# A change to a kernel

A Trainium2 kernel in raw Bass. Each change is traced through the code before it is run; then its result is given, and at the end why.

## The inputs

From the reference program:

~~~python
D_MODEL = 1024
BATCH = 1
SEQ = 1024
DEPTH = 1
MIX_WIDTH = D_MODEL // 2
HG_KEY_DIM = 128
HG_HEADS = MIX_WIDTH // HG_KEY_DIM
HG_VAL_DIM = MIX_WIDTH // HG_HEADS
HG_KEY_WIDTH = HG_HEADS * HG_KEY_DIM
HG_WIDTH = HG_HEADS * HG_VAL_DIM
HG_CHUNK = 64
DIFF_HEAD_DIM = 64
DIFF_HEADS = MIX_WIDTH // (2 * DIFF_HEAD_DIM)
DIFF_QK_WIDTH = DIFF_HEADS * 2 * DIFF_HEAD_DIM
DIFF_V_WIDTH = DIFF_HEADS * 2 * DIFF_HEAD_DIM
Q_BLOCK = 128
IN_WIDTH = 2 * HG_KEY_WIDTH + 2 * HG_WIDTH + 2 * DIFF_QK_WIDTH + 2 * DIFF_V_WIDTH + 2 * D_MODEL
RMS_EPS = 1e-6
kernel_name = "hybrid_hgrn2_diffattn_gated_block"
_drawn_inputs = setup_inputs
def setup_inputs(seed: int = 0) -> dict:
    key = jax.random.key(seed)
    ks = jax.random.split(key, 20)
    f32 = jnp.float32
    n = lambda k, shape, s: jax.random.normal(k, shape, f32) * s
    return {
        "x": n(ks[0], (BATCH, SEQ, D_MODEL), 1.0),
        "c": n(ks[1], (BATCH, D_MODEL), 1.0),
        "w_ada": n(ks[2], (DEPTH, D_MODEL, 3 * D_MODEL), D_MODEL ** -0.5),
        "b_ada": n(ks[3], (DEPTH, 3 * D_MODEL), 0.01),
        "g_pre": 1.0 + n(ks[4], (DEPTH, D_MODEL), 0.02),
        "g_post": 1.0 + n(ks[5], (DEPTH, D_MODEL), 0.02),
        "w_in": n(ks[6], (DEPTH, D_MODEL, IN_WIDTH), D_MODEL ** -0.5),
        "lb_logits": n(ks[7], (DEPTH + 1, HG_KEY_WIDTH), 0.5),
        "hg_norm_gain": 1.0 + n(ks[8], (DEPTH, HG_WIDTH), 0.02),
        "lambda_q1": n(ks[9], (DEPTH, DIFF_HEAD_DIM), 0.1),
        "lambda_k1": n(ks[10], (DEPTH, DIFF_HEAD_DIM), 0.1),
        "lambda_q2": n(ks[11], (DEPTH, DIFF_HEAD_DIM), 0.1),
        "lambda_k2": n(ks[12], (DEPTH, DIFF_HEAD_DIM), 0.1),
        "diff_norm_gain": 1.0 + n(ks[13], (DEPTH, DIFF_V_WIDTH), 0.02),
        "w_branch_a": n(ks[14], (DEPTH, HG_WIDTH, D_MODEL), HG_WIDTH ** -0.5),
        "w_branch_b": n(ks[15], (DEPTH, DIFF_V_WIDTH, D_MODEL), DIFF_V_WIDTH ** -0.5),
        "w_out": n(ks[16], (DEPTH, D_MODEL, D_MODEL), D_MODEL ** -0.5),
    }
def setup_inputs(seed=0):
    import zlib
    import numpy as np
    out = dict(_drawn_inputs(seed))
    spreads = {}
    factors = {'b_ada': 3.826,
     'g_pre': 3.243,
     'g_post': 13.595,
     'hg_norm_gain': 31.342,
     'lambda_q1': 27.691,
     'lambda_k1': 41.558,
     'lambda_k2': 37.352,
     'diff_norm_gain': 38.007,
     'lambda_q2': 8.0}
    for name, (base, spread) in spreads.items():
        noise = np.random.default_rng([zlib.crc32(name.encode()), seed]).standard_normal(out[name].shape)
        drawn = base * np.exp(spread * noise) if base else spread * noise
        out[name] = __import__('jax').numpy.asarray(drawn.astype(out[name].dtype))
    for name, factor in factors.items():
        out[name] = (out[name] * factor).astype(out[name].dtype)
    return out
~~~

## The kernel

This version passes the check below. Parts that the changes do not touch are left out, as marked.

~~~python
from contextlib import ExitStack
import numpy as np
import concourse.bass as bass
from concourse import mybir
ALU = mybir.AluOpType
ACT = mybir.ActivationFunctionType
AX_X = mybir.AxisListType.X
F32 = mybir.dt.float32
F32R = mybir.dt.float32r
I32 = mybir.dt.int32
P = 128
D = 1024
S = 1024
KT = D // P
NT = S // P
HALF = 512
HEADS = 4
MIX = 512
LEVELS = [1, 2, 4, 8, 16, 32, 64]
EPS = 1e-6
LAM_INIT = 0.8 - 0.6 * 1.0
NEG = -1e30
BIG = 2.0 ** 64
DOWN = 2.0 ** -8
UP = 2.0 ** 16
RS = 2.0 ** -12
OVER = P / (RS * 2.0 ** 128)
RS_HALF = 2.0 ** -6
SCRATCH = 1024
BASE = {"q": 0, "f": 512, "i": 1024, "hg": 1536, "dq": 2048, "dk": 2560, "dv": 3072, "dg": 3584,
        "ma": 4096, "mb": 5120}
PAIRS = [("f", "q"), ("i", "hg"), ("dv", "dq"), ("dk", "dg")]
GROUPS = 4 * (HEADS + 2)
PROD = 7
STEPS = GROUPS * PROD
ROUND = 4 * PROD
M1, M2, M6, M5, M7, M3, M4 = range(PROD)
COPIED = (M1, M6, M5, M4)
ADDED = (M2, M7, M3)
def tile_of(g, j):
    r, pair = divmod(g, 4)
    if r < HEADS:
        return PAIRS[pair][j], r
    return ("ma" if r == HEADS else "mb"), 2 * pair + j
def at_product(r, kind_pair, x):
    return PROD * (4 * r + kind_pair) + x
def use(n):
    return n - 6
def slot(v):
    return v % 4 if v < 8 else (v - 8) % 3
def ring_at(v):
    return v - 3 if v < 11 else v - 2
def high_on_act(g):
    return g >= 2
def act_highs(v):
    return v - use(2 * PROD)
def pool_highs(v):
    return v
def act_reads(n):
    return sum((m % PROD) in COPIED for m in range(n + 1))
def dve_reads(n):
    return sum((m % PROD) in ADDED for m in range(2 * PROD, n + 1))
SLOTS = 2 * STEPS
ROUND_SLOTS = 2 * ROUND
ROWS = [7, 6, 5, 4, 3, 2, 1, 0]
QK_AT = [2, 7, 12, 17, 22, 27, 32, 36]
EXP_AT = [4, 9, 14, 19, 24, 29, 34, 37]
COMB_AT = [6, 11, 16, 21, 26, 31, 35, 39]
TR_AT = [(8, 9), (13, 14), (18, 19), (23, 24), (28,), (33,), (37,), (41,)]
PV_AT = [11, 16, 21, 26, 30, 35, 39, 43]
DVT_AT = (0, 3)
SSB_AT = (34, 49)
CLIPB_AT, SQB_AT, OVERB_AT, ROOTB_AT, FINB_AT = (30, 47), (31, 48), (42, 51), (45, 54), (46, 55)
GATEB_AT, MULB_AT = (10, 13), (11, 14)
F_AT = (10, 13)
LEV_AT = [18, 23, 28, 32, 37, 41, 45, 48]
VT_AT, KT_AT, ST_AT, O_AT, SSA_AT = (21, 26), (50, 51), (53, 54), (56, 57), (61, 63)
CLIPA_AT, SQA_AT, OVERA_AT, ROOTA_AT, FINA_AT = (58, 59), (59, 60), (63, 70), (73, 73), (75, 76)
GATEA_AT, MULA_AT = (25, 28), (26, 29)
GATEA_0, MULA_0 = (30, 33), (31, 34)
SUM_HIGH_AT = {16: M6, 20: M5, 24: M7, 28: M4}
SUM_LOW_AT = {17: M6, 21: M5, 26: M7, 30: M4}
EVICT_AT = {19: (2, 0), 23: (2, 1), 27: (3, 0), 29: (3, 1)}
PIECES = [(0, 2), (2, 4), (4, 8)]
def units(m):
    out = []
    for h in range(HEADS):
        s = m - ROUND_SLOTS * (h + 1)
        for name, at in (("dvt", DVT_AT), ("ssb", SSB_AT)):
            out += [(name, h, z) for z in range(2) if s == at[z]]
        for p, i in enumerate(ROWS):
            if s == PV_AT[p]:
                out.append(("pv", h, i))
            if s == QK_AT[p]:
                out.append(("qk", h, i))
            out += [("tr", h, 2 * i + half) for half, at in enumerate(TR_AT[p]) if s == at]
    for h in range(HEADS):
        s = m - ROUND_SLOTS * h
        if s in LEV_AT:
            out.append(("lev", h, LEV_AT.index(s)))
        for name, at in (("vt", VT_AT), ("kt", KT_AT), ("st", ST_AT), ("o", O_AT), ("ssa", SSA_AT)):
            out += [(name, h, z) for z in range(2) if s == at[z]]
    return out
def attention(m, at):
    return [(h, z) for h in range(HEADS) for z in range(len(at)) if m == ROUND_SLOTS * (h + 1) + at[z]]
def recurrence(m, at, first=None):
    return [(h, z) for h in range(HEADS) for z in range(len(at))
            if m == ROUND_SLOTS * h + (first if first and h == 0 else at)[z]]
ORDER = [u for m in range(SLOTS) for u in units(m)]
AT = {u: n for n, u in enumerate(ORDER)}
BANK_Y = {"ssa": "act", "pv": "act", "kt": "act", "o": "act", "lev": "dve", "st": "dve"}
BANK_X = {"tr": "act", "vt": "act", "dvt": "act", "ssb": "act"}
def row_no(h, i):
    return NT * h + NT - 1 - i
def before(u, names):
    return sum(x[0] in names for x in ORDER[:AT[u]])
def y_act(u):
    return before(u, [k for k, e in BANK_Y.items() if e == "act"])
def y_dve(u):
    return before(u, [k for k, e in BANK_Y.items() if e == "dve"])
def x_act(u):
    return before(u, list(BANK_X))
Y_ALL_ACT = sum(BANK_Y.get(u[0]) == "act" for u in ORDER)
Y_ALL_DVE = sum(BANK_Y.get(u[0]) == "dve" for u in ORDER)
X_ALL = sum(u[0] in BANK_X for u in ORDER)
def tr_count(rows):
    h, p = divmod(rows, NT)
    return 12 * h + p + min(p, 4)
def build(nc, x, c, w_ada, b_ada, g_pre, g_post, w_in, lb_logits, hg_norm_gain, lambda_q1, lambda_k1,
          lambda_q2, lambda_k2, diff_norm_gain, w_branch_a, w_branch_b, w_out, out):
    ctx = ExitStack()
    with ctx:
        BLOCK = 4096
        START = SCRATCH + 128
        def block_at(name, at, n=1, dt=F32, shape=None):
            return nc.alloc_sbuf_tensor_at(name, shape or [P, int(n * 1024)], dt, offset=START + int(at * BLOCK))
# ... lines 137 to 139 left out
        ADA_AT = [[8 + kk / 2 for kk in range(KT)], [12 + kk / 2 for kk in range(KT)],
                  [4 + kk for kk in range(KT)]]
        ada = [[block_at(f"ada{p}_{kk}", ADA_AT[p][kk], (b - a) / 4) for kk in range(KT)]
               for p, (a, b) in enumerate(PIECES)]
        acc = block_at("acc", 36, 2)
        sq_x = block_at("sq_x", 38)
        x_in = block_at("x_in", 20, 8)
# ... lines 147 to 178 left out
        Y_AT = [36, 38, 40, 41, 43, 37, 39, 42]
# ... lines 180 to 189 left out
        WO_RAW = [24, 25, 26, 27, 12, 13, 14, 15]
        WO_HI = [0, 1, 2, 3, 4, 5, 6, 7]
# ... lines 192 to 199 left out
        def small(name, n, dt=F32):
            t = nc.alloc_sbuf_tensor_at(name, [P, n], dt, offset=small_at[0])
            small_at[0] += 4 * ((n + 7) // 8 * 8)
            return t
        ident = small("ident", P)
        causal = small("causal", P)
        ones = small("ones", P)
# ... lines 207 to 209 left out
        def col(n):
            used[0] += n
            return cols[:, used[0] - n:used[0]]
        c_col, b_mod, b_gate = col(KT), col(2 * KT), col(KT)
        pre_col, post_col = col(KT), col(KT)
        gain_a, gain_b, lb_raw = col(HEADS), col(HEADS), col(2 * HEADS)
        VECS = used[0]
        vec_cols = cols[:, 0:VECS]
        c_sig, c_silu, gate_col = col(KT), col(KT), col(KT)
# ... lines 219 to 226 left out
        ss_o, r_o, t_o = col(NT), col(NT), col(1)
        assert used[0] <= 256
        o_dram = [nc.dram_tensor(f"o_kept{b}", [HEADS, P, S], F32).ap() for b in "ab"]
        pj = [ctx.enter_context(nc.psum_tensor(f"pj{n}", [P, HALF], F32)) for n in range(2)]
        sp = ctx.enter_context(nc.psum_tensor("sp", [P, 2, 1024], F32))
        bx = ctx.enter_context(nc.psum_tensor("bx", [P, HALF], F32))
        by = ctx.enter_context(nc.psum_tensor("by", [P, HALF], F32))
        def sem(name):
            return ctx.enter_context(nc.semaphore(name))
        s_small = sem("s_small")
        s_vect = sem("s_vect")
        s_vec = sem("s_vec")
        s_lam = sem("s_lam")
        s_xl = [sem(f"s_xl{n}") for n in range(NT)]
        s_ada = [[sem(f"s_ada{p}_{kk}") for kk in range(KT // 2)] for p in range(2)]
        s_const = sem("s_const")
        s_sigc = sem("s_sigc")
# ... lines 244 to 247 left out
        s_rsq = sem("s_rsq")
        s_xna, s_xnb = sem("s_xna"), sem("s_xnb")
        s_xtr = sem("s_xtr")
        s_xt = sem("s_xt")
        s_acc = sem("s_acc")
        s_modp = sem("s_modp")
        s_mod = sem("s_mod")
        s_lb = sem("s_lb")
        s_gain = sem("s_gain")
        s_dv = sem("s_dv")
        s_b, s_bh, s_bl = sem("s_b"), sem("s_bh"), sem("s_bl")
# ... lines 259 to 265 left out
        s_wlo = sem("s_wlo")
        s_first = sem("s_first")
        s_proj = sem("s_proj")
# ... lines 269 to 325 left out
        mod_bank = sp[:, 1, HALF:2 * HALF]
        first_banks = [[by[:, :], bx[:, :]], [pj[0][:, :], pj[1][:, :]],
                       [sp[:, 0, 0:HALF], sp[:, 0, HALF:2 * HALF]], [sp[:, 1, 0:HALF], mod_bank]]
        XT_BANKS = [0, 1, 2, 3, 4, 5, 6, 0, 4, 5, 6, 4, 5, 6, 4, 5]
        xt_bank = [[first_banks[j][th] for th in range(2) for j in range(4)][n] for n in XT_BANKS]
        def part(t, n):
            return t[:, n * HALF:(n + 1) * HALF]
        def home(g, j, half):
            name, n = tile_of(g, j)
            buf = {"f": f, "q": q, "i": stage, "hg": gate_a, "dq": dq, "dk": dk, "dv": stage, "dg": gate_b,
                   "ma": y[n % KT], "mb": sb[n % KT]}[name]
            return part(buf, half)
        def y_free(eng, e):
            eng.wait_ge(s_unit["o"], 2 * HEADS)
            if e == 4:
                eng.wait_ge(s_unit["dvt"], 2 * HEADS)
            elif e == 5:
                eng.wait_ge(s_unit["ssa"], 2 * HEADS)
            elif e in (3, 7):
                eng.wait_ge(s_oah, 2 * HEADS)
        @block.sync
        def _(sp_):
            def load_w(g):
                for m in range(4):
                    j, kh = divmod(m, 2)
                    name, n = tile_of(g, j)
                    base = BASE[name] + P * n
                    sp_.dma_start(w_raw[g % 2][m][:, :].rearrange("p (k n) -> p k n", k=4),
                                  w_in_v[:, 4 * kh:4 * kh + 4, base:base + P]).then_inc(s_wq[g % 2][m], 16)
            def load_wb(m):
                b, mm = divmod(m, KT)
                if m >= 2:
                    sp_.wait_ge(s_wblo, m - 1)
                src = (w_branch_a if b == 0 else w_branch_b)[0].rearrange("(k p) n -> p k n", p=P)
                sp_.dma_start(wb_raw[m % 2][:, :].rearrange("p (k n) -> p k n", k=HEADS),
                              src[:, :, mm * P:(mm + 1) * P]).then_inc(s_wb[m % 2], 16)
            def load_half(g, kh):
                for j in range(2):
                    name, n = tile_of(g, j)
                    base = BASE[name] + P * n
                    sp_.dma_start(w_raw[g][2 * j + kh][:, :].rearrange("p (k n) -> p k n", k=4),
                                  w_in_v[:, 4 * kh:4 * kh + 4, base:base + P]).then_inc(s_wq[g][2 * j + kh], 16)
            w_mod = w_ada[0, :, 0:2 * D].rearrange("k (z f) -> k z f", z=2)
            for half in range(2):
                for t in range(4 * half, 4 * half + 4):
                    sp_.dma_start(x_in[:, t * D:(t + 1) * D], x_v[t * P:(t + 1) * P, :]).then_inc(s_xl[t], 16)
                load_half(half, 0)
            for p, (a, b) in enumerate(PIECES):
                for kk in range(KT):
                    if p == 2 and kk == 0:
                        sp_.wait_ge(s_acc, KT)
                    sp_.dma_start(ada[p][kk][:, :].rearrange("p (z f) -> p z f", z=2),
                                  w_mod[kk * P:(kk + 1) * P, :, a * P:b * P]).then_inc(s_ada[p % 2][kk // 2], 16)
            for half in range(2):
                load_half(half, 1)
            for n, t in enumerate((lambda_q1, lambda_k1, lambda_q2, lambda_k2)):
                sp_.dma_start(lam_in[:, n, :], t.to_broadcast([P, 64])).then_inc(s_lam, 16)
            for g in range(2, GROUPS):
                sp_.wait_ge(s_wlo, 6 if g == 2 else use(PROD * (g - 1)))
                load_w(g)
                if g == 3:
                    sp_.wait_ge(s_bl, 16)
                    sp_.wait_ge(s_t4, 1)
                    sp_.wait_ge(s_t3, 1)
# ... lines 390 to 401 left out
            for b in range(2):
                sp_.wait_ge(s_kept[b], 16 * HEADS)
            sp_.wait_ge(s_wlo, use(PROD * (GROUPS - 1)))
            load_wb(0)
            load_wb(1)
            sp_.wait_ge(s_proj, use(STEPS - PROD + M1) + 1)
            for h in range(HEADS):
                sp_.dma_start(o_raw[0][h][:, :], o_dram[0][h]).then_inc(s_or[0], 16)
            sp_.wait_ge(s_proj, use(STEPS - PROD + M5) + 1)
            for h in range(HEADS):
                sp_.dma_start(o_raw[1][h][:, :], o_dram[1][h]).then_inc(s_or[1], 16)
            sp_.wait_ge(s_proj, use(STEPS - 1) + 1)
            for kk in range(4):
                sp_.dma_start(wo_raw[kk][:, :], w_out[0, kk * P:(kk + 1) * P, :]).then_inc(s_wo[kk], 16)
# ... lines 416 to 434 left out
        N_IDENT = 10 + 1
        N_CONST = 10 + 2 + 6 + 6
        @block.gpsimd
        def _(pool):
            def select(view, pattern, base, mult, fill, op=ALU.is_ge):
                pool.affine_select(out=view, in_=view, compare_op=op, fill=fill, base=base,
                                   pattern=pattern, channel_multiplier=mult).then_inc(s_const, 1)
                done[0] += 1
# ... lines 443 to 455 left out
            def combine(dst, a, b, op):
                if sums[0]:
                    pool.wait_ge(s_wsum, sums[0])
                pool.tensor_tensor(dst[:, :], a[:, :], b[:, :], op).then_inc(s_wsum, 1)
                sums[0] += 1
                pool.wait_ge(s_wsum, sums[0])
            def ring_free(v):
                if v >= 4:
                    pool.wait_ge(s_proj, ring_at(v))
            def high(v, raw):
                pool.tensor_copy(w_hi[slot(v)][:, :], raw[:, :]).then_inc(s_whi, 1)
            def low(v, g, raw):
                if high_on_act(g):
                    pool.wait_ge(s_whj, act_highs(v) + 1)
                else:
                    pool.wait_ge(s_whi, pool_highs(v) + 1)
                pool.tensor_tensor(w_lo[slot(v)][:, :], raw[:, :], w_hi[slot(v)][:, :].bitcast(F32),
                                   ALU.subtract).then_inc(s_wlo, 1)
            def split(v, g, raw):
                if not high_on_act(g):
                    high(v, raw)
                low(v, g, raw)
            def first_sum(g):
                for e in (0, 2):
                    pool.wait_ge(s_wq[g % 2][e], 16 * (g // 2 + 1))
                combine(w_raw[g % 2][2], w_raw[g % 2][0], w_raw[g % 2][2], ALU.subtract)
# ... lines 482 to 519 left out
            def wb_low(m):
                z = m % 2
                pool.wait_ge(s_wb[z], 16 * (m // 2 + 1))
                if m >= 2:
                    pool.wait_ge(s_unit["br"], 2 * (m - 1))
                else:
                    pool.wait_ge(s_kept[0], 16 * HEADS)
                pool.tensor_copy(wb_hi[z][:, :], wb_raw[z][:, :]).then_inc(s_wbhi, 1)
                pool.wait_ge(s_wbhi, m + 1)
                pool.tensor_tensor(wb_lo[z][:, :], wb_raw[z][:, :], wb_hi[z][:, :].bitcast(F32),
                                   ALU.subtract).then_inc(s_wblo, 1)
            def wo_low(kk):
                pool.wait_ge(s_wohi, kk + 1)
                pool.tensor_tensor(wo_lo[kk][:, :], wo_raw[kk][:, :], wo_hi[kk][:, :].bitcast(F32),
                                   ALU.subtract).then_inc(s_wolo, 1)
# ... lines 535 to 541 left out
        def _(pe):
            def unit(u):
# ... lines 544 to 632 left out
                last.then_inc(s_unit[name], 1)
            pe.wait_ge(s_const, N_IDENT)
            pe.wait_ge(s_small, 7 * 16)
            pe.transpose(mod_bank[:, 0:VECS], vec_rows[0:VECS, :], ident[0:VECS, 0:VECS]).then_inc(s_vect, 1)
            def x_block(n):
                half, kk = divmod(n, KT)
                if n == 0:
                    pe.wait_ge(s_xna, 4)
                elif n == KT:
                    pe.wait_ge(s_xnb, 4)
                if n == 7:
                    pe.wait_ge(s_xt, 1)
                elif n >= 8:
                    pe.wait_ge(s_xt, n - 3 if n < 11 else n - 2)
                for t in range(4):
                    last = pe.transpose(xt_bank[n][:, t * P:(t + 1) * P],
                                        x_in[:, (4 * half + t) * D + kk * P:(4 * half + t) * D + (kk + 1) * P], ident[:, :])
                last.then_inc(s_xtr, 1)
            def mod_columns(p):
                a, b = PIECES[p]
                pe.wait_ge(s_acc, KT * (p + 1))
                if p:
                    pe.wait_ge(s_mod, p)
                for z in range(2):
                    for e in range(a, b):
                        c0 = 2 * P * a + z * P * (b - a) + P * (e - a)
                        last = pe.matmul(mod_bank[:, KT * z + e:KT * z + e + 1], acc[:, c0:c0 + P], ones[:, 0:1],
                                         start=True, stop=True)
                last.then_inc(s_modp, 1)
            def first_product(j, kh, th, kk):
                ks = slice(kk * P, (kk + 1) * P)
                v = 4 * kh + j
                bank, wh, wl = first_banks[j][th], w_hi[slot(v)][:, ks], w_lo[slot(v)][:, ks]
                m = ((M1, M7), (M2, M3))[kh][th]
                first, last = kh == 0 and kk == 0, kh == 1 and kk == 3
                pe.matmul(bank, wh, part(b_hi[m], kk), start=first, stop=False, skip_group_check=True)
                pe.matmul(bank, wh, part(b_lo[m], kk), start=False, stop=False, skip_group_check=True)
                return pe.matmul(bank, wl, part(b_hi[m], kk), start=False, stop=last, skip_group_check=True)
            for n in range(KT):
                x_block(n)
            pe.wait_ge(s_const, N_CONST)
            pe.wait_ge(s_vec, 1)
            mod_columns(0)
            pe.wait_ge(s_xt, KT)
            for _ in range(2):
                pe.matmul(first_banks[3][0], ident[:, :], sc[:, 0:HALF], start=True, stop=True)
            for kk in range(4):
                pe.wait_ge(s_bl, kk + 1)
                for j in range(4):
                    if kk == 0:
                        pe.wait_ge(s_wlo, j + 1)
                    first_product(j, 0, 0, kk)
                if kk == 0:
                    mod_columns(1)
                elif kk < 3:
                    for n in range(4):
                        x_block(KT + 4 * (kk - 1) + n)
            mod_columns(2)
            pe.wait_ge(s_xt, 2 * KT)
            for j in range(4):
                if j == 3:
                    pe.wait_ge(s_mod, len(PIECES))
                for kk in range(4):
                    if j == 0:
                        pe.wait_ge(s_bl, 4 + kk + 1)
                    last = first_product(j, 0, 1, kk)
                last.then_inc(s_proj, 1)
            for j, th in ((0, 0), (1, 0), (0, 1), (1, 1)):
                pe.wait_ge(s_wlo, 5 + j)
                for kk in range(4):
                    if j == 0:
                        pe.wait_ge(s_bl, 8 + 4 * th + kk + 1)
                    last = first_product(j, 1, th, kk)
                last.then_inc(s_proj if th else s_first, 1)
            for n in range(16):
                if n < PROD * 2:
                    for u in units(2 * PROD + n):
                        unit(u)
                j, th, kk = 2 + n // 8, n // 4 % 2, n % 4
                if n % 8 == 0:
                    pe.wait_ge(s_wlo, 5 + j)
                last = first_product(j, 1, th, kk)
                if kk == 3:
                    last.then_inc(s_proj if th else s_first, 1)
            def product(n, half):
                g, m = divmod(n, PROD)
                v = use(n)
                if half == 0:
# ... lines 721 to 724 left out
                    else:
                        pe.wait_ge(s_pjd, dve_reads(n - 2))
                    pe.wait_ge(s_wlo, v + 1)
                    if g == 2 and m in (M6, M5, M7, M4):
                        pe.wait_ge(s_blo[m], 1)
# ... lines 730 to 736 left out
                if half == 1:
                    last.then_inc(s_proj, 1)
            for m in range(4 * PROD, SLOTS):
                if m == 53:
# ... lines 741 to 794 left out
        def _(act):
# ... lines 796 to 800 left out
            def square(t):
                act.wait_ge(s_xl[t], 16)
                if t:
                    act.wait_ge(s_ssx, t)
                act.activation(sq_x[:, :], x_in[:, t * D:(t + 1) * D], ACT.Square,
                               accum_out=ss_x[:, t:t + 1]).then_inc(s_ssx, 1)
            def root(half):
                act.wait_ge(s_rx, half + 1)
                r = r_x[:, 4 * half:4 * half + 4]
                act.activation(r, r, ACT.Sqrt, scale=RS_HALF * RS_HALF).then_inc(s_rsq, 1)
            def scale_x(t):
                x_t = x_in[:, t * D:(t + 1) * D]
                act.activation(x_t, x_t, ACT.Copy, scale=r_x[:, t:t + 1]).then_inc(s_xnb, 1)
            def x_out(n):
                half, kk = divmod(n, KT)
                act.wait_ge(s_xtr, n + 1)
                act.activation(part(xq[kk // 4][half], kk % 4), xt_bank[n], ACT.Copy).then_inc(s_xt, 1)
            HI_OF = ((M1, M7), (M2, M3))
            def affine(e):
                kh, th, kk = e // 8, e // 4 % 2, e % 4
                t = part(xq[kh][th], kk)
                act.wait_ge(s_xt, KT * th + 4 * kh + kk + 1)
                act.activation(t, t, ACT.Identity, scale=mod_s[:, 4 * kh + kk:4 * kh + kk + 1],
                               bias=mod_b[:, 4 * kh + kk:4 * kh + kk + 1]).then_inc(s_b, 1)
            def block_high(e):
                kh, th, kk = e // 8, e // 4 % 2, e % 4
                act.wait_ge(s_b, e + 1)
                act.activation(part(b_hi[HI_OF[kh][th]], kk), part(xq[kh][th], kk), ACT.Copy).then_inc(s_bh, 1)
            def blocks(e0, e1):
                affine(e0)
                for e in range(e0 + 1, e1):
                    affine(e)
                    block_high(e - 1)
                block_high(e1 - 1)
            square(0)
            square(1)
            act.wait_ge(s_vec, 1)
            act.activation(c_sig, c_col, ACT.Sigmoid).then_inc(s_sigc, 1)
            act.wait_ge(s_lb, 1)
            act.activation(lb, lb_diff, ACT.Sigmoid).then_inc(s_sigc, 1)
            act.activation(one_less_lb, lb_diff, ACT.Sigmoid, scale=-1.0).then_inc(s_sigc, 1)
            square(2)
            square(3)
            root(0)
            for t in range(4, NT):
                square(t)
            root(1)
            act.wait_ge(s_rsq, 2)
            for n in range(4):
                x_out(n)
            scale_x(4)
            x_out(4)
            x_out(5)
            scale_x(5)
            x_out(6)
            x_out(7)
            act.wait_ge(s_mod, 1)
            blocks(0, 2)
            scale_x(6)
            scale_x(7)
            act.wait_ge(s_mod, 2)
            blocks(2, 4)
            for n in range(KT, KT + 4):
                x_out(n)
            blocks(4, 5)
            for n in range(KT + 4, 2 * KT):
                x_out(n)
            blocks(5, 8)
            act.wait_ge(s_mod, 3)
            blocks(8, 16)
            def first_out(j, th):
                if th:
                    act.wait_ge(s_proj, 5 + j)
                else:
                    act.wait_ge(s_first, j + 1)
                act.activation(part((f, q, stage, gate_a)[j], th), first_banks[j][th], ACT.Copy).then_inc(s_pja, 1)
            def sum_high(m, raw):
                act.activation(b_hi[m][:, :], raw[:, :], ACT.Copy).then_inc(s_bhi[m], 1)
            def event(n):
                g, m = divmod(n, PROD)
                r = g // 4
                if m not in COPIED:
                    return
                act.wait_ge(s_proj, use(n) + 1)
                bank = pj[n % 2]
                if m == M1:
# ... lines 887 to 917 left out
            def gate_sig(gate, half):
                if gates[0]:
                    act.wait_ge(s_gm, gates[0])
                act.activation(sig[:, :], part(gate, half), ACT.Sigmoid).then_inc(s_gs, 1)
                gates[0] += 1
# ... lines 923 to 942 left out
            def merge_gate(g, m, j, half):
                if m == M4:
                    act.wait_ge(s_pja, act_reads(PROD * g + m))
                else:
                    act.wait_ge(s_pjd, dve_reads(PROD * g + m))
                act.activation(home(g, j, half), home(g, j, half), ACT.Sigmoid).then_inc(s_ms, 1)
# ... lines 949 to 1014 left out
            def o_high(b):
                act.wait_ge(s_or[b], 16 * HEADS)
                act.wait_ge(s_proj, use(STEPS - PROD + (M2 if b == 0 else M7)) + 1)
                for h in range(HEADS):
                    act.activation(o_hi[b][:, h * S:(h + 1) * S], o_raw[b][h][:, :], ACT.Copy).then_inc(s_ohi[b], 1)
# ... lines 1020 to 1093 left out
            def wo_high(kk):
                act.wait_ge(s_wo[kk], 16)
                if kk == 4:
                    act.wait_ge(s_unit["br"], 16)
                act.activation(wo_hi[kk][:, :], wo_raw[kk][:, :], ACT.Copy).then_inc(s_wohi, 1)
# ... lines 1099 to 1113 left out
            for t in range(NT):
# ... lines 1115 to 1118 left out
                act.wait_ge(s_ro, t + 1)
                act.activation(r_o[:, t:t + 1], r_o[:, t:t + 1], ACT.Sqrt).then_inc(s_rsqo, 1)
        @block.vector
        def _(dve):
            seq = [0]
            def then(ins):
                seq[0] += 1
                ins.then_inc(s_dv, 1)
                dve.wait_ge(s_dv, seq[0])
            dve.wait_ge(s_vect, 1)
            dve.tensor_copy(vec_cols, mod_bank[:, 0:VECS]).then_inc(s_vec, 1)
            dve.wait_ge(s_vec, 1)
            dve.tensor_tensor(lb_diff, lb_raw[:, 0:HEADS], lb_raw[:, HEADS:2 * HEADS], ALU.subtract).then_inc(s_lb, 1)
            dve.wait_ge(s_sigc, 1)
            then(dve.tensor_tensor(c_silu, c_col, c_sig, ALU.mult))
            dve.tensor_scalar(gain_a, gain_a, RS_HALF, None, ALU.mult)
            dve.tensor_scalar(gain_b, gain_b, (1.0 - LAM_INIT) * RS_HALF, None, ALU.mult).then_inc(s_gain, 1)
            def norm(half):
                dve.wait_ge(s_ssx, 4 * half + 4)
                ts = slice(4 * half, 4 * half + 4)
                then(dve.tensor_scalar(ss_x[:, ts], ss_x[:, ts], RS / D, EPS * RS, ALU.mult, ALU.add))
                dve.reciprocal(r_x[:, ts], ss_x[:, ts]).then_inc(s_rx, 1)
            def scale_x(t):
                x_t = x_in[:, t * D:(t + 1) * D]
                dve.tensor_scalar(x_t, x_t, r_x[:, t:t + 1], None, ALU.mult).then_inc(s_xna, 1)
            def add_ada(p, kk):
                a, b = PIECES[p]
                part_acc = acc[:, 2 * P * a:2 * P * b]
                if kk % 2 == 0:
                    dve.wait_ge(s_ada[p % 2][kk // 2], 64 if p == 2 else 32)
                if kk == 0:
                    dve.tensor_scalar(part_acc, ada[p][kk][:, :], c_silu[:, 0:1], None, ALU.mult).then_inc(s_acc, 1)
                else:
                    dve.wait_ge(s_acc, KT * p + kk)
                    dve.scalar_tensor_tensor(out=part_acc, in0=ada[p][kk][:, :], scalar=c_silu[:, kk:kk + 1], in1=part_acc,
                                             op0=ALU.mult, op1=ALU.add).then_inc(s_acc, 1)
            def mod_piece(p):
                a, b = PIECES[p]
                dve.wait_ge(s_modp, p + 1)
                psum = mod_bank[:, 0:2 * KT].rearrange("p (z e) -> p z e", z=2)
                then(dve.tensor_tensor(mod_both[:, :, a:b], psum[:, :, a:b], b_both[:, :, a:b], ALU.add))
                dve.scalar_tensor_tensor(out=mod_s[:, a:b], in0=mod_1[:, a:b], scalar=1.0, in1=pre_col[:, a:b], op0=ALU.add,
                                         op1=ALU.mult).then_inc(s_mod, 1)
            LO_OF = ((M1, M7), (M2, M3))
            def block_low(e):
                kh, th, kk = e // 8, e // 4 % 2, e % 4
                m = LO_OF[kh][th]
                dve.wait_ge(s_bh, e + 1)
                dve.tensor_tensor(part(b_lo[m], kk), part(xq[kh][th], kk), part(b_hi[m], kk).bitcast(F32),
                                  ALU.subtract).then_inc(s_bl, 1)
            norm(0)
            dve.wait_ge(s_rsq, 1)
            for t in range(4):
                scale_x(t)
            norm(1)
            for kk in range(KT):
                add_ada(0, kk)
            add_ada(1, 0)
            add_ada(1, 1)
            mod_piece(0)
            add_ada(1, 2)
            add_ada(1, 3)
            block_low(0)
            add_ada(1, 4)
            add_ada(1, 5)
            block_low(1)
            add_ada(1, 6)
            add_ada(1, 7)
            add_ada(2, 0)
            mod_piece(1)
            add_ada(2, 1)
            block_low(2)
            add_ada(2, 2)
            block_low(3)
            add_ada(2, 3)
            add_ada(2, 4)
            add_ada(2, 5)
            block_low(4)
            add_ada(2, 6)
            add_ada(2, 7)
            mod_piece(2)
            for e in range(5, 8):
                block_low(e)
            for kk in range(4):
                dve.tensor_tensor(part(b_raw[M5], kk), part(xq[0][1], kk), part(xq[0][0], kk), ALU.subtract).then_inc(s_t1, 1)
                block_low(8 + kk)
# ... lines 1205 to 1210 left out
            dve.tensor_tensor(b_raw[M4][:, :], xq[1][0][:, :], b_raw[M6][:, :], ALU.subtract).then_inc(s_t4, 1)
            dve.wait_ge(s_proj, 4)
            dve.tensor_tensor(b_raw[M7][:, :], xq[1][1][:, :], xq[0][1][:, :], ALU.subtract).then_inc(s_t3, 1)
            def sum_low(m, raw):
                dve.wait_ge(s_bhi[m], 1)
                dve.tensor_tensor(b_lo[m][:, :], raw[:, :], b_hi[m][:, :].bitcast(F32), ALU.subtract).then_inc(s_blo[m], 1)
            dve.wait_ge(s_gain, 1)
            dve.wait_ge(s_sigc, 3)
            dve.wait_ge(s_const, N_CONST)
            def event(n):
                g, m = divmod(n, PROD)
# ... lines 1222 to 1257 left out
            def gate_mul(gate, half):
                gates[0] += 1
                dve.wait_ge(s_gs, gates[0])
                dve.tensor_tensor(part(gate, half), part(gate, half), sig[:, :], ALU.mult).then_inc(s_gm, 1)
            fs = {1: f[:, :], 2: f2[:, :], 4: f[:, 0:256], 8: f[:, 256:384], 16: f[:, 384:448], 32: f[:, 448:480],
                  64: f64_, 128: f128_}
            def update(g):
                pairs = fs[g].rearrange("p (b s) -> p b s", s=2)
                qv = q[:, :].rearrange("p (b s j) -> p b s j", s=2, j=g)[:, :, 1, :]
                kv = k[:, :].rearrange("p (b s j) -> p b s j", s=2, j=g)[:, :, 0, :]
                shape = [P, 512 // g, g]
                dve.tensor_tensor(qv, qv, pairs[:, :, 0:1].to_broadcast(shape), ALU.mult)
                dve.tensor_tensor(kv, kv, pairs[:, :, 1:2].to_broadcast(shape), ALU.mult).then_inc(s_upd, 1)
# ... lines 1271 to 1330 left out
            def clip_a(h, n):
                dve.wait_ge(s_ya, y_act(("o", h, n)) + 1)
                dve.tensor_scalar(part(k, n), part(oa, n), BIG, -BIG, ALU.min, ALU.max).then_inc(s_clipa, 1)
            def clip_b(h, e):
                dve.wait_ge(s_ya, y_act(("pv", h, 0 if e else 4)) + 1)
                dve.wait_ge(s_gm, gates[0])
                if h or e:
                    dve.wait_ge(s_obh, 2 * h + e)
                dve.tensor_scalar(sig[:, :], part(ob, 1 - e), BIG, -BIG, ALU.min, ALU.max).then_inc(s_clipb, 1)
            def over(buf, done):
                then(dve.reciprocal(buf, buf))
                dve.scalar_tensor_tensor(out=buf, in0=buf, scalar=OVER, in1=buf, op0=ALU.is_gt, op1=ALU.mult).then_inc(done, 1)
            def combine(h, i):
                w, pair = (i + 1) * P, 2 * (i % 2)
                dve.wait_ge(s_exp, 2 * row_no(h, i) + 2)
                then(dve.reciprocal(rden[:, 0:2], den[:, pair:pair + 2]))
                then(dve.tensor_scalar(p1[:, 0:w], p1[:, 0:w], rden[:, 1:2], neg_lam, ALU.mult, ALU.mult))
                dve.scalar_tensor_tensor(out=p0[i % 2][:, 0:w], in0=p0[i % 2][:, 0:w], scalar=rden[:, 0:1], in1=p1[:, 0:w],
                                         op0=ALU.mult, op1=ALU.add).then_inc(s_comb, 1)
            def finish(o, root, gain, gate, done):
                then(dve.tensor_tensor(o, o, root, ALU.mult))
                dve.scalar_tensor_tensor(out=o, in0=o, scalar=gain, in1=gate, op0=ALU.mult, op1=ALU.mult).then_inc(done, 1)
            def o_low(b):
                for h in range(HEADS):
                    dve.wait_ge(s_ohi[b], h + 1)
                    if h == 0:
                        dve.wait_ge(s_proj, use(STEPS - PROD + (M6 if b == 0 else M3)) + 1)
                    cut = slice(h * S, (h + 1) * S)
                    dve.tensor_tensor(o_lo[b][:, cut], o_raw[b][h][:, :], o_hi[b][:, cut].bitcast(F32),
                                      ALU.subtract).then_inc(s_olo[b], 1)
# ... lines 1361 to 1418 left out
            def y_low(m):
                dve.wait_ge(s_yhi, m + 1)
                dve.tensor_tensor(y_lo[m][:, :], y[m][:, :], y_hi[m][:, :].bitcast(F32),
                                  ALU.subtract).then_inc(s_ylo, 1)
# ... lines 1423 to 1453 left out
_INS = ["x", "c", "w_ada", "b_ada", "g_pre", "g_post", "w_in", "lb_logits", "hg_norm_gain", "lambda_q1", "lambda_k1",
        "lambda_q2", "lambda_k2", "diff_norm_gain", "w_branch_a", "w_branch_b", "w_out"]
def kernel(**inputs):
# ... lines 1457 to 1460 left out
    for name in _INS:
        a = np.ascontiguousarray(inputs[name])
        arrays[f"in_{name}"] = a
        args.append(nc.dram_tensor(f"in_{name}", a.shape, mybir.dt.from_np(a.dtype), kind="ExternalInput").ap())
    out = nc.dram_tensor("out_x", inputs["x"].shape, F32, kind="ExternalOutput").ap()
# ... lines 1466 to 1469 left out
~~~

## The check

Each version is built for the chip and then run in the instruction-level simulator with its race detector on. The run must end, and the outputs must be finite and agree with the reference within bounds. A version can fail by a data race, a semaphore race, a deadlock, NaN or inf, wrong values, a read of memory that it has not written, or a refusal by the build. The simulator fills memory that was never written with NaN and refuses most reads of bytes that still belong to an earlier tile.

## Change 1, to the kernel above

~~~diff
--- before.py
+++ after.py
@@ -82,6 +82,8 @@
 SUM_LOW_AT = {17: M6, 21: M5, 26: M7, 30: M4}
 EVICT_AT = {19: (2, 0), 23: (2, 1), 27: (3, 0), 29: (3, 1)}
 PIECES = [(0, 2), (2, 4), (4, 8)]
+DIRECT = [[4, 5, 6, 7], [0, 1, 2, 3]]
+ADDS = [4, 8, 16]
 def units(m):
     out = []
     for h in range(HEADS):
@@ -326,7 +328,7 @@
         mod_bank = sp[:, 1, HALF:2 * HALF]
         first_banks = [[by[:, :], bx[:, :]], [pj[0][:, :], pj[1][:, :]],
                        [sp[:, 0, 0:HALF], sp[:, 0, HALF:2 * HALF]], [sp[:, 1, 0:HALF], mod_bank]]
-        XT_BANKS = [0, 1, 2, 3, 4, 5, 6, 0, 4, 5, 6, 4, 5, 6, 4, 5]
+        XT_BANKS = [0, 1, 2, 3, 4, 5, 6, 0, 6, 4, 5, 6, 6, 6, 6, 6]
         xt_bank = [[first_banks[j][th] for th in range(2) for j in range(4)][n] for n in XT_BANKS]
         def part(t, n):
             return t[:, n * HALF:(n + 1) * HALF]
@@ -366,16 +368,22 @@
                     sp_.dma_start(w_raw[g][2 * j + kh][:, :].rearrange("p (k n) -> p k n", k=4),
                                   w_in_v[:, 4 * kh:4 * kh + 4, base:base + P]).then_inc(s_wq[g][2 * j + kh], 16)
             w_mod = w_ada[0, :, 0:2 * D].rearrange("k (z f) -> k z f", z=2)
-            for half in range(2):
+            def load_x(half):
                 for t in range(4 * half, 4 * half + 4):
                     sp_.dma_start(x_in[:, t * D:(t + 1) * D], x_v[t * P:(t + 1) * P, :]).then_inc(s_xl[t], 16)
-                load_half(half, 0)
-            for p, (a, b) in enumerate(PIECES):
+            def load_piece(p):
+                a, b = PIECES[p]
                 for kk in range(KT):
-                    if p == 2 and kk == 0:
-                        sp_.wait_ge(s_acc, KT)
                     sp_.dma_start(ada[p][kk][:, :].rearrange("p (z f) -> p z f", z=2),
                                   w_mod[kk * P:(kk + 1) * P, :, a * P:b * P]).then_inc(s_ada[p % 2][kk // 2], 16)
+            load_x(0)
+            load_half(0, 0)
+            load_piece(0)
+            load_half(1, 0)
+            load_piece(1)
+            load_x(1)
+            sp_.wait_ge(s_modp, 1)
+            load_piece(2)
             for half in range(2):
                 load_half(half, 1)
             for n, t in enumerate((lambda_q1, lambda_k1, lambda_q2, lambda_k2)):
@@ -636,28 +644,38 @@
             pe.transpose(mod_bank[:, 0:VECS], vec_rows[0:VECS, :], ident[0:VECS, 0:VECS]).then_inc(s_vect, 1)
             def x_block(n):
                 half, kk = divmod(n, KT)
-                if n == 0:
-                    pe.wait_ge(s_xna, 4)
-                elif n == KT:
-                    pe.wait_ge(s_xnb, 4)
+                if n == KT:
+                    pe.wait_ge(s_xna, 6)
+                    pe.wait_ge(s_xnb, 2)
                 if n == 7:
                     pe.wait_ge(s_xt, 1)
-                elif n >= 8:
-                    pe.wait_ge(s_xt, n - 3 if n < 11 else n - 2)
+                elif n == 11:
+                    pe.wait_ge(s_xt, 9)
+                elif n >= 12:
+                    pe.wait_ge(s_xt, n)
                 for t in range(4):
                     last = pe.transpose(xt_bank[n][:, t * P:(t + 1) * P],
                                         x_in[:, (4 * half + t) * D + kk * P:(4 * half + t) * D + (kk + 1) * P], ident[:, :])
                 last.then_inc(s_xtr, 1)
+            def mod_direct(p, kk):
+                a, b = PIECES[p]
+                pe.wait_ge(s_ada[p][kk // 2], 32)
+                for z in range(2):
+                    for e in range(a, b):
+                        c0 = z * P * (b - a) + P * (e - a)
+                        last = pe.matmul(mod_bank[:, KT * z + e:KT * z + e + 1], ada[p][kk][:, c0:c0 + P], c_silu[:, kk:kk + 1],
+                                         start=(p == 0 and kk == DIRECT[p][0] and z == 0 and e == a), stop=False, skip_group_check=True)
+                return last
             def mod_columns(p):
                 a, b = PIECES[p]
-                pe.wait_ge(s_acc, KT * (p + 1))
-                if p:
+                pe.wait_ge(s_acc, ADDS[p])
+                if p == 2:
                     pe.wait_ge(s_mod, p)
                 for z in range(2):
                     for e in range(a, b):
                         c0 = 2 * P * a + z * P * (b - a) + P * (e - a)
                         last = pe.matmul(mod_bank[:, KT * z + e:KT * z + e + 1], acc[:, c0:c0 + P], ones[:, 0:1],
-                                         start=True, stop=True)
+                                         start=(p == 2), stop=True, skip_group_check=True)
                 last.then_inc(s_modp, 1)
             def first_product(j, kh, th, kk):
                 ks = slice(kk * P, (kk + 1) * P)
@@ -668,14 +686,28 @@
                 pe.matmul(bank, wh, part(b_hi[m], kk), start=first, stop=False, skip_group_check=True)
                 pe.matmul(bank, wh, part(b_lo[m], kk), start=False, stop=False, skip_group_check=True)
                 return pe.matmul(bank, wl, part(b_hi[m], kk), start=False, stop=last, skip_group_check=True)
-            for n in range(KT):
-                x_block(n)
-            pe.wait_ge(s_const, N_CONST)
-            pe.wait_ge(s_vec, 1)
-            mod_columns(0)
-            pe.wait_ge(s_xt, KT)
             for _ in range(2):
                 pe.matmul(first_banks[3][0], ident[:, :], sc[:, 0:HALF], start=True, stop=True)
+            for t in range(4):
+                if t == 3:
+                    pe.wait_ge(s_xnb, 1)
+                else:
+                    pe.wait_ge(s_xna, t + 1)
+                for n in range(KT - 1):
+                    last = pe.transpose(xt_bank[n][:, t * P:(t + 1) * P], x_in[:, t * D + n * P:t * D + (n + 1) * P], ident[:, :])
+                    if t == 3:
+                        last.then_inc(s_xtr, 1)
+                if t == 1:
+                    pe.wait_ge(s_gain, 1)
+                if t >= 1:
+                    mod_direct(0, DIRECT[0][t - 1])
+            mod_direct(0, DIRECT[0][3])
+            mod_columns(0)
+            x_block(KT - 1)
+            pe.wait_ge(s_const, N_CONST)
+            for kk in DIRECT[1]:
+                mod_direct(1, kk)
+            pe.wait_ge(s_xt, KT)
             for kk in range(4):
                 pe.wait_ge(s_bl, kk + 1)
                 for j in range(4):
@@ -684,26 +716,34 @@
                     first_product(j, 0, 0, kk)
                 if kk == 0:
                     mod_columns(1)
-                elif kk < 3:
-                    for n in range(4):
-                        x_block(KT + 4 * (kk - 1) + n)
-            mod_columns(2)
+            for n in range(4):
+                x_block(KT + n)
+            pe.wait_ge(s_xt, KT + 3)
+            for kk in range(4):
+                pe.wait_ge(s_bl, 4 + kk + 1)
+                for j in range(2):
+                    last = first_product(j, 0, 1, kk)
+                    if kk == 3:
+                        last.then_inc(s_proj, 1)
+                x_block(KT + 4 + kk)
+                if kk == 1:
+                    mod_columns(2)
             pe.wait_ge(s_xt, 2 * KT)
-            for j in range(4):
+            for j in range(2, 4):
                 if j == 3:
                     pe.wait_ge(s_mod, len(PIECES))
                 for kk in range(4):
-                    if j == 0:
-                        pe.wait_ge(s_bl, 4 + kk + 1)
                     last = first_product(j, 0, 1, kk)
                 last.then_inc(s_proj, 1)
-            for j, th in ((0, 0), (1, 0), (0, 1), (1, 1)):
-                pe.wait_ge(s_wlo, 5 + j)
+            for th in range(2):
                 for kk in range(4):
-                    if j == 0:
-                        pe.wait_ge(s_bl, 8 + 4 * th + kk + 1)
-                    last = first_product(j, 1, th, kk)
-                last.then_inc(s_proj if th else s_first, 1)
+                    pe.wait_ge(s_bl, 8 + 4 * th + kk + 1)
+                    for j in range(2):
+                        if kk == 0 and th == 0:
+                            pe.wait_ge(s_wlo, 5 + j)
+                        last = first_product(j, 1, th, kk)
+                        if kk == 3:
+                            last.then_inc(s_proj if th else s_first, 1)
             for n in range(16):
                 if n < PROD * 2:
                     for u in units(2 * PROD + n):
@@ -832,40 +872,45 @@
                     affine(e)
                     block_high(e - 1)
                 block_high(e1 - 1)
-            square(0)
-            square(1)
+            act.wait_ge(s_const, 3)
+            act.activation(t_o, ones[:, 0:1], ACT.Sqrt)
+            for t in range(4):
+                square(t)
+            root(0)
             act.wait_ge(s_vec, 1)
             act.activation(c_sig, c_col, ACT.Sigmoid).then_inc(s_sigc, 1)
             act.wait_ge(s_lb, 1)
             act.activation(lb, lb_diff, ACT.Sigmoid).then_inc(s_sigc, 1)
             act.activation(one_less_lb, lb_diff, ACT.Sigmoid, scale=-1.0).then_inc(s_sigc, 1)
-            square(2)
-            square(3)
-            root(0)
-            for t in range(4, NT):
+            act.wait_ge(s_rsq, 1)
+            scale_x(3)
+            act.activation(t_o, ones[:, 0:1], ACT.Sqrt)
+            for n in range(KT):
+                x_out(n)
+            act.wait_ge(s_mod, 1)
+            blocks(0, 1)
+            blocks(1, 2)
+            square(4)
+            square(5)
+            act.wait_ge(s_mod, 2)
+            blocks(2, 4)
+            for t in range(6, NT):
                 square(t)
             root(1)
             act.wait_ge(s_rsq, 2)
-            for n in range(4):
+            scale_x(7)
+            x_out(KT)
+            blocks(4, 5)
+            for n in range(KT + 1, KT + 3):
                 x_out(n)
-            scale_x(4)
-            x_out(4)
-            x_out(5)
-            scale_x(5)
-            x_out(6)
-            x_out(7)
-            act.wait_ge(s_mod, 1)
-            blocks(0, 2)
-            scale_x(6)
-            scale_x(7)
-            act.wait_ge(s_mod, 2)
-            blocks(2, 4)
-            for n in range(KT, KT + 4):
-                x_out(n)
-            blocks(4, 5)
-            for n in range(KT + 4, 2 * KT):
-                x_out(n)
-            blocks(5, 8)
+            blocks(5, 6)
+            x_out(KT + 3)
+            x_out(KT + 4)
+            blocks(6, 7)
+            x_out(KT + 5)
+            blocks(7, 8)
+            x_out(KT + 6)
+            x_out(KT + 7)
             act.wait_ge(s_mod, 3)
             blocks(8, 16)
             def first_out(j, th):
@@ -1129,10 +1174,6 @@
             dve.tensor_copy(vec_cols, mod_bank[:, 0:VECS]).then_inc(s_vec, 1)
             dve.wait_ge(s_vec, 1)
             dve.tensor_tensor(lb_diff, lb_raw[:, 0:HEADS], lb_raw[:, HEADS:2 * HEADS], ALU.subtract).then_inc(s_lb, 1)
-            dve.wait_ge(s_sigc, 1)
-            then(dve.tensor_tensor(c_silu, c_col, c_sig, ALU.mult))
-            dve.tensor_scalar(gain_a, gain_a, RS_HALF, None, ALU.mult)
-            dve.tensor_scalar(gain_b, gain_b, (1.0 - LAM_INIT) * RS_HALF, None, ALU.mult).then_inc(s_gain, 1)
             def norm(half):
                 dve.wait_ge(s_ssx, 4 * half + 4)
                 ts = slice(4 * half, 4 * half + 4)
@@ -1146,10 +1187,10 @@
                 part_acc = acc[:, 2 * P * a:2 * P * b]
                 if kk % 2 == 0:
                     dve.wait_ge(s_ada[p % 2][kk // 2], 64 if p == 2 else 32)
-                if kk == 0:
-                    dve.tensor_scalar(part_acc, ada[p][kk][:, :], c_silu[:, 0:1], None, ALU.mult).then_inc(s_acc, 1)
+                if kk == (0, KT // 2, 0)[p]:
+                    dve.tensor_scalar(part_acc, ada[p][kk][:, :], c_silu[:, kk:kk + 1], None, ALU.mult).then_inc(s_acc, 1)
                 else:
-                    dve.wait_ge(s_acc, KT * p + kk)
+                    dve.wait_ge(s_acc, ADDS[p] - (KT // 2, KT, KT)[p] + kk)
                     dve.scalar_tensor_tensor(out=part_acc, in0=ada[p][kk][:, :], scalar=c_silu[:, kk:kk + 1], in1=part_acc,
                                              op0=ALU.mult, op1=ALU.add).then_inc(s_acc, 1)
             def mod_piece(p):
@@ -1168,37 +1209,42 @@
                                   ALU.subtract).then_inc(s_bl, 1)
             norm(0)
             dve.wait_ge(s_rsq, 1)
-            for t in range(4):
-                scale_x(t)
-            norm(1)
-            for kk in range(KT):
+            scale_x(0)
+            scale_x(1)
+            dve.wait_ge(s_sigc, 1)
+            then(dve.tensor_tensor(c_silu, c_col, c_sig, ALU.mult))
+            dve.tensor_scalar(gain_a, gain_a, RS_HALF, None, ALU.mult)
+            dve.tensor_scalar(gain_b, gain_b, (1.0 - LAM_INIT) * RS_HALF, None, ALU.mult).then_inc(s_gain, 1)
+            scale_x(2)
+            for kk in range(4):
                 add_ada(0, kk)
-            add_ada(1, 0)
-            add_ada(1, 1)
             mod_piece(0)
-            add_ada(1, 2)
-            add_ada(1, 3)
+            add_ada(1, 4)
             block_low(0)
-            add_ada(1, 4)
             add_ada(1, 5)
             block_low(1)
             add_ada(1, 6)
             add_ada(1, 7)
+            mod_piece(1)
+            block_low(2)
+            block_low(3)
             add_ada(2, 0)
-            mod_piece(1)
             add_ada(2, 1)
-            block_low(2)
-            add_ada(2, 2)
-            block_low(3)
-            add_ada(2, 3)
+            norm(1)
+            dve.wait_ge(s_rsq, 2)
+            for t in range(4, 7):
+                scale_x(t)
+            for kk in range(2, 4):
+                add_ada(2, kk)
+            block_low(4)
             add_ada(2, 4)
             add_ada(2, 5)
-            block_low(4)
+            block_low(5)
             add_ada(2, 6)
             add_ada(2, 7)
+            block_low(6)
+            block_low(7)
             mod_piece(2)
-            for e in range(5, 8):
-                block_low(e)
             for kk in range(4):
                 dve.tensor_tensor(part(b_raw[M5], kk), part(xq[0][1], kk), part(xq[0][0], kk), ALU.subtract).then_inc(s_t1, 1)
                 block_low(8 + kk)
~~~

### Trace

1. The diff, in order.
 - `DIRECT`, `ADDS`: new constants, splitting the `w_ada` pieces between PE and DVE.
 - `XT_BANKS`: transpose blocks 8 to 15 now use banks 6,4,5,6,6,6,6,6.
 - SP: order is now x half 0, weights, piece 0, weights, piece 1, x half 1. Piece 2 waits `s_modp` 1 instead of `s_acc` 8.
 - `x_block`: waits on `s_xna`, `s_xnb` and `s_xt` change.
 - `mod_direct`: new matmuls of `ada` by `c_silu` into `mod_bank`.
 - `mod_columns`: waits `ADDS[p]`, waits `s_mod` only for p=2, and starts only for p=2.
 - PE prologue: warm-up moves to the front, transposes go by tile, and the products are interleaved.
 - ACT: dummy Sqrt into `t_o`, squares 4 to 7 later, `x_out` and `blocks` interleaved.
 - DVE: `c_silu` and the gains move, half of pieces 0 and 1 are added, `norm(1)` is later.

2. Does `s_acc` count correctly? Piece 0 adds kk 0..3 with waits `4-4+kk`, giving 1,2,3 and ending at 4. Piece 1 starts at kk=4 (count 5), then waits `8-8+kk` = 5,6,7 and ends at 8. Piece 2 waits `16-8+kk` = 9..15 and ends at 16. `ADDS` = 4, 8, 16 matches, and PE takes kk 4..7 of piece 0 and 0..3 of piece 1, so all eight terms are covered.

3. Is `ada` reused too early? Piece 0 lies at blocks 8..12 and piece 2 at 4..12. Piece 2 waits `s_modp` 1, raised by the last matmul of `mod_columns(0)`. That follows `s_acc` 4 and all `mod_direct(0, ...)` on PE. The Trainium skill's TensorE page states that matmuls start and complete in program order, so the reads are finished. `s_ada[0]` reaches 32 from piece 0 alone before piece 2 is issued, and DVE waits 64 for piece 2. This closes.

4. Are the accumulation bits right? `mod_direct(0, 4)` starts only at z=0, e=0. That start clears the bank's bits on all four quadrants, since M=128. Columns 1, 8 and 9 then overwrite, and later kk accumulate. `mod_columns(0)` adds with start false. Columns 2,3,10,11 still have clear bits, so piece 1 begins by overwriting. Piece 2 uses one started matmul per column; clearing bits leaves older data. Values are right.

5. The first write to `mod_bank` against DVE's `tensor_copy(vec_cols, mod_bank...)`: the removed `s_vec` wait is replaced by `pe.wait_ge(s_gain, 1)` at t=1. DVE raises `s_gain` after its own `s_vec` wait, and `then` completes `c_silu` before it. Both the bank and the operand are covered.

6. Next, `mod_bank` between pieces. The old `mod_columns(1)` had `if p: pe.wait_ge(s_mod, p)`, holding PE until DVE had read the bank. The new one waits only for p=2. For `mod_columns(1)` itself, `s_bl` 1 precedes it, which needs `s_bh` 1, and ACT gets there after `act.wait_ge(s_mod, 1)`, so that call is ordered. But are the new `mod_direct(1, kk)` writes ordered too?
 PE after `mod_columns(0)`: `x_block(7)` waits `s_xt` 1, then `s_const`, then `s_ada[1][0]` 32, then the matmul writes columns 2,3,10,11 of `mod_bank`.
 DVE at the same point: `mod_piece(0)` waits `s_modp` 1 and reads `psum[:, :, 0:2]`, columns 0,1,8,9 of the same bank.
 `s_xt` 1 comes from ACT's `x_out(0)`, which waits only on `s_xtr`. `s_const` is the pool's and `s_ada[1]` the DMAs'. None depends on the DVE read, and `pe.wait_ge(s_xt, KT)` comes after these matmuls. No printed wait orders the read before the writes. The columns differ, but the Trainium skill's PSUM page says a TensorE write and a VectorE read of one bank and quadrant collide even at disjoint columns.

7. Transpose banks. Blocks 0..6 go to banks 0..6; block 7 reuses bank 0 after `s_xt` 1. Block 8 (bank 6) follows `s_xt` 8. Block 11 waits 9, so `x_out(8)` has drained bank 6. Blocks 12..15 wait n each. The first th=1 products write banks 4 and 5 after `s_xt` 11, covering `x_out(9)` and `x_out(10)`. No reuse is early.

8. Scaled tiles. DVE scales 0,1,2 (`s_xna` 3) and 4,5,6 (6); ACT scales 3 and 7 (`s_xnb` 1, 2). PE waits 1,2,3 and `s_xnb` 1, then 6 and 2. `s_rsq` 1 and 2 follow all four squares of a half. Matches.

9. Deadlock? ACT `x_out(8)` needs block 8, which needs `norm(1)`. DVE reaches it after `block_low(3)`, and ACT supplies `s_bh` 4 from `blocks(2, 4)`. PE then needs `s_xt` 11, given after `blocks(4, 5)` and two outs. Block 12 needs `s_bl` 5 and `s_xt` 12, both reachable. `mod_columns(2)` needs `s_acc` 16, and DVE reaches it after `block_low(5)`. PE's kk=2 needs `s_bl` 7 and kk=3 needs 8; ACT gives `s_bh` 8 after `x_out(13)`. No cycle.

10. `s_proj`: products j=0,1 give 1,2, then j=2,3 give 3,4; the next loops give `s_first` 1,2 and `s_proj` 5,6. The pool's `ring_at` values 1,2,3,4,5 still name the last reader of each slot. `first_out` waits `5 + j`. Unchanged meaning.

11. Others. The two `t_o` writes are separated by ACT's wait for `s_rsq` 1. The warm-up reads `sc` after only `N_IDENT` counts; the line that fills `sc` is left out. `square(4)` writes `sq_x` after the first `x_out`, and DVE's first write of `b_raw[M5]` may precede transposes 14 and 15; the layouts of `xq` and `b_raw` are left out too.

12. Counts, values and progress hold. The fault that printed lines support is step 6: `mod_direct(1, ...)` writes `mod_bank` with nothing ordering it after `mod_piece(0)`'s read. The forecast is a data race on that PSUM bank. The remaining doubt is whether the detector judges by bank when the columns are disjoint.

Verdict before the run: it fails with a data race (chance of passing: 27 in 100).

### Result

The version failed with a data race.

~~~text
PsumBankConflict: PSUM bank conflict (core 0): DVE READ(sp) and the earlier PE WRITE(sp) both use PSUM bank 5, partitions 0-31, and nothing orders them: the earlier instruction is PE instruction #62 and engine DVE is only synchronized with PE instructions through #51.
Prior Instruction I-1682 :  PE Matmult out=[dt.float32@sp_set+1546:[[2048, 128], [1, 1]]] in=[dt.float32@cols_234_set+73:[[256, 128], [1, 1]], dt.float32@ada1_1_79_set+256:[[512, 128], [1, 128]]] start_tensor_calc=False stop_tensor_calc=False tile_size=(128, 128) tile_position=(0, 0) 
Current Instruction I-8473 : DVE TensorTensor wait:S[s_modp]>=1 out=[dt.float32@cols_234_set+88:[[256, 128], [8, 2], [1, 2]]] in=[dt.float32@sp_set+1536:[[2048, 128], [8, 2], [1, 2]], dt.float32@cols_234_set+8:[[256, 128], [8, 2], [1, 2]]] op=AluOpType.add  update:S[s_dv]++1
~~~

## Trying a fix

Step 6 found this fault: PE #62 is `mod_direct(1, 1)` writing column 10 (1546 - 1536), and the DVE read waiting `s_modp` 1 is `mod_piece(0)`. The PE writes need `s_mod` 1, which follows that read; waiting before the `DIRECT[1]` loop covers all of them.

~~~diff
--- before.py
+++ after.py
@@ -706,4 +706,5 @@
             x_block(KT - 1)
             pe.wait_ge(s_const, N_CONST)
+            pe.wait_ge(s_mod, 1)
             for kk in DIRECT[1]:
                 mod_direct(1, kk)
~~~

`mod_piece(0)` completes its bank read through `then` before raising `s_mod`, so the wait orders every piece 1 write behind it. It needs only `mod_columns(0)`, already issued on PE, so no cycle arises. `mod_columns(2)` still waits for 2. The risk is a hidden second fault: the layouts of `sq_x` against `xq`, or of `b_raw[M5]` against `x_in`, which step 11 left open. Chance of passing: 70 in 100.

The patched version passed the check.

The pass confirms the missing order was the reported fault, and shows none at the places step 11 left open, though the version was not run on a chip. The wait cures it: `s_mod` 1 comes one DVE instruction after the read. The patch gives up overlapping piece 1's direct matmuls with `mod_piece(0)`. Moving that loop behind `pe.wait_ge(s_bl, kk + 1)` at `kk` 0 would also order it.

## Why change 1 failed

The deciding rule, from the Trainium skill's PSUM page and the check's message, is that accesses by two engines conflict by bank and quadrant, so disjoint columns do not help. Before the change, PE wrote no piece 1 column until `mod_columns(1)`, guarded by `if p: pe.wait_ge(s_mod, p)`. A chip would be harmed whenever the accesses overlap: the page gives a collision error and mostly wrong read data. Not run on a chip.

The trace in hindsight. The forecast of the trace was right, and step 6 decided it. The message settles step 12's doubt: disjoint columns in one bank are flagged. Step 11 rested on left-out lines for the filling of `sc`, the reuse of `sq_x` and the first write of `b_raw[M5]`. The patched version leaves those places as they were and passes, so they are no fault under this check. Its pass also agrees with steps 2, 8, 9 and 10, whose counts recompute.

To carry over. When matmuls for the next piece are hoisted ahead of a wait that protected another engine's read of the same PSUM bank and quadrant, check that each hoisted write is ordered after that read, even where the columns are disjoint.
